# A change to a kernel

A Trainium2 kernel in Tile for eight cores. Each change is traced through the code before it is run; then its result is given, and at the end why.

## The inputs

From the reference program:

~~~python
D_MODEL = 1024
BATCH = 1
SEQ = 1024
DEPTH = 1
MEM_LEN = 256
EPS = 1e-6
SB_HEADS = 16
SB_HEAD_DIM = 64
SB_WIDTH = SB_HEADS * SB_HEAD_DIM
SB_BLOCK = 128
SSD_EXPAND = 2
SSD_INNER = SSD_EXPAND * D_MODEL
SSD_HEAD_DIM = 64
SSD_HEADS = SSD_INNER // SSD_HEAD_DIM
SSD_GROUPS = 4
SSD_HEADS_PER_GROUP = SSD_HEADS // SSD_GROUPS
SSD_STATE = 128
SSD_CONV = 4
SSD_CHUNK = 128
SSD_CONV_DIM = SSD_INNER + 2 * SSD_GROUPS * SSD_STATE
MEM_HEADS = 4
MEM_HEAD_DIM = 256
MEM_WIDTH = MEM_HEADS * MEM_HEAD_DIM
N_BRANCHES = 3
D_FF = 4 * D_MODEL
IN_SIZES = (3 * SB_WIDTH, SSD_INNER, SSD_CONV_DIM, SSD_HEADS, MEM_WIDTH, N_BRANCHES * D_MODEL)
D_IN_PROJ = int(sum(IN_SIZES))
SPLIT_POINTS = tuple(int(v) for v in np.cumsum(IN_SIZES)[:-1])
kernel_name = "hybrid_gated_stickbreak_ssd_memxattn_block"
_drawn_inputs = setup_float32
def setup_float32(seed: int = 0) -> dict:
    key = jax.random.key(0)
    ks = jax.random.split(key, 24)
    nrm = jax.random.normal
    f32 = jnp.float32
    def gain(k, n):
        return 1.0 + 0.05 * nrm(k, (DEPTH, n), f32)
    dt0 = jnp.exp(jax.random.uniform(ks[6], (DEPTH, SSD_HEADS), f32, minval=np.log(1e-3), maxval=np.log(1e-1)))
    dt_bias = dt0 + jnp.log(-jnp.expm1(-dt0))
    return {
        "x": nrm(ks[0], (BATCH, SEQ, D_MODEL), f32),
        "mem": nrm(ks[1], (BATCH, MEM_LEN, D_MODEL), f32),
        "norm_mix_pre": gain(ks[2], D_MODEL),
        "w_in": nrm(ks[3], (DEPTH, D_MODEL, D_IN_PROJ), f32) * D_MODEL ** -0.5,
        "conv_w": nrm(ks[4], (DEPTH, SSD_CONV, SSD_CONV_DIM), f32) * SSD_CONV ** -0.5,
        "conv_b": 0.02 * nrm(ks[5], (DEPTH, SSD_CONV_DIM), f32),
        "dt_bias": dt_bias,
        "a_log": jnp.log(jax.random.uniform(ks[7], (DEPTH, SSD_HEADS), f32, minval=1.0, maxval=16.0)),
        "d_skip": 1.0 + 0.1 * nrm(ks[8], (DEPTH, SSD_HEADS), f32),
        "ssd_norm": gain(ks[9], SSD_INNER),
        "norm_mem": gain(ks[10], D_MODEL),
        "w_mem_kv": nrm(ks[11], (DEPTH, D_MODEL, 2 * MEM_WIDTH), f32) * D_MODEL ** -0.5,
        "w_sb_out": nrm(ks[12], (DEPTH, SB_WIDTH, D_MODEL), f32) * SB_WIDTH ** -0.5,
        "w_ssd_out": nrm(ks[13], (DEPTH, SSD_INNER, D_MODEL), f32) * SSD_INNER ** -0.5,
        "w_mem_out": nrm(ks[14], (DEPTH, MEM_WIDTH, D_MODEL), f32) * MEM_WIDTH ** -0.5,
        "w_o": nrm(ks[15], (DEPTH, D_MODEL, D_MODEL), f32) * D_MODEL ** -0.5,
        "norm_mix_post": gain(ks[16], D_MODEL),
        "norm_mlp_pre": gain(ks[17], D_MODEL),
        "w_up": nrm(ks[18], (DEPTH, D_MODEL, D_FF), f32) * D_MODEL ** -0.5,
        "w_down": nrm(ks[19], (DEPTH, D_FF, D_MODEL), f32) * D_FF ** -0.5,
        "norm_mlp_post": gain(ks[20], D_MODEL),
    }
def setup_float32(seed=0):
    import zlib
    import numpy as np
    out = dict(_drawn_inputs(seed))
    spreads = {}
    factors = {'conv_b': 16.615, 'norm_mem': 8.0, 'd_skip': 7.632, 'ssd_norm': 8.0}
    for name, (base, spread) in spreads.items():
        noise = np.random.default_rng([zlib.crc32(name.encode()), seed]).standard_normal(out[name].shape)
        drawn = base * np.exp(spread * noise) if base else spread * noise
        out[name] = __import__('jax').numpy.asarray(drawn.astype(out[name].dtype))
    for name, factor in factors.items():
        out[name] = (out[name] * factor).astype(out[name].dtype)
    return out
def setup_inputs():
    return {k: jnp.asarray(v).astype(jnp.bfloat16) for k, v in setup_float32(0).items()}
~~~

## The kernel

This version passes the check below. Parts that the changes do not touch are left out, as marked.

~~~python
import contextlib
import concourse.bass as bass
from concourse import mybir
BF = mybir.dt.bfloat16
F32 = mybir.dt.float32
AF = mybir.ActivationFunctionType
OP = mybir.AluOpType
AX = mybir.AxisListType
EPS = 1e-6
ALL = [list(range(8))]
def input_shard_spec():
    return {}
def kernel(tc, ins, outs):
    nc = tc.nc
    out = outs[0]
    x = ins["x"][0]
    w_in = ins["w_in"][0].rearrange("(k p) c -> p k c", p=128)
    w_kv = ins["w_mem_kv"][0].rearrange("(k p) c -> p k c", p=128)
    w_sb = ins["w_sb_out"][0].rearrange("(k p) c -> p k c", p=128)
    w_ssd = ins["w_ssd_out"][0].rearrange("(k p) c -> p k c", p=128)
    w_mo = ins["w_mem_out"][0].rearrange("(k p) c -> p k c", p=128)
    w_o = ins["w_o"][0].rearrange("(k p) c -> p k c", p=128)
    w_up = ins["w_up"][0].rearrange("(k p) c -> p k c", p=128)
    w_down = ins["w_down"][0].rearrange("(k p) c -> p k c", p=128)
    pid = nc.sync.partition_id()
    gid = pid // 2
    V, S, G, T = nc.vector, nc.scalar, nc.gpsimd, nc.tensor
    def mm(o, lhsT, rhs, start, stop):
        return T.matmul(o, lhsT, rhs, start=start, stop=stop, skip_group_check=True)
    with tc.sbuf_pool(name="cst", bufs=1) as cst, tc.sbuf_pool(name="act", bufs=1) as act, tc.sbuf_pool(name="tmp", bufs=2) as tmp, \
            tc.sbuf_pool(name="wbig", bufs=8) as wbig, tc.psum_pool(name="ps", bufs=7) as psp, \
            tc.psum_pool(name="pa", bufs=1) as pap, nc.allow_low_precision(reason="bf16 activations"), \
            nc.allow_non_contiguous_dma(reason="slices"), contextlib.ExitStack() as est:
        def bank(dt=F32):
            t = psp.tile([128, 512] if dt == F32 else [128, 1024], dt, tag="b", name="bank")
            return t
        def s2(name, shape=(128, 1024), dt=BF):
            return act.tile(list(shape), dt, name=name, tag="s2", bufs=13)
        xt = []
        def xload(t, eng):
            xi = s2(f"x{t}")
            eng.dma_start(out=xi[:], in_=x[t * 128:(t + 1) * 128, :])
            xt.append(xi)
        def wslot(cols, name):
            return wbig.tile([128, 8, cols], BF, name=name, tag="w")
        def wload(w, c0, cols, off, src=None):
            nc.sync.dma_start(out=w[:, :, c0:c0 + cols], in_=(src if src is not None else w_in)[:, :, bass.ds(off, cols)])
        prow = cst.tile([40, 128], BF, name="prow")
        xload(0, nc.sync)
        nc.scalar.dma_start(out=prow[0:8, :], in_=ins["norm_mix_pre"][0].rearrange("(r c) -> r c", c=128))
        nc.scalar.dma_start(out=prow[8:16, :], in_=ins["norm_mem"][0].rearrange("(r c) -> r c", c=128))
# ... lines 52 to 68 stand in the diff
        wload(wx, 384, 128, 7680 + gid * 128)
        crow = cst.tile([20, 128], BF, name="crow")
        cw = ins["conv_w"][0]
        cb = ins["conv_b"]
# ... lines 73 to 94 stand in the diff
        gpost = cst.tile([128, 1024], BF, name="gpost")
        gmlp = cst.tile([128, 1024], BF, name="gmlp")
        nc.sync.dma_start(out=gpost[:], in_=ins["norm_mix_post"][0].partition_broadcast(128))
        nc.sync.dma_start(out=gmlp[:], in_=ins["norm_mlp_post"][0].partition_broadcast(128))
        def a2a(dst, src):
            with tc.collective(replica_groups=ALL, shared_outs=[dst], sems=1) as cc:
                cc.remote_dma_broadcast_einops(dst, src, remote_sem=cc.sems[0], rearrange="R p S f -> S p R f")
                cc.wait_inc(cc.sems[0], 16, acquire=[dst])
        chunks = {}
        def big(key, src, shape):
            w = wbig.tile(shape, BF, name="wchunk", tag="w")
            nc.sync.dma_start(out=w[:], in_=src)
            chunks[key] = w
        ident = cst.tile([128, 128], BF, name="ident")
        V.memset(ident[:], 1.0)
        tri = cst.tile([128, 128], BF, name="tri")
        V.memset(tri[:], 1.0)
        tril = cst.tile([128, 128], BF, name="tril")
        V.memset(tril[:], 1.0)
        ones = cst.tile([128, 128], BF, name="ones")
        V.memset(ones[:], 1.0)
        umat = cst.tile([128, 128], BF, name="umat")
        V.memset(umat[:], 1.0)
        G.affine_select(out=ident[:], in_=ident[:], compare_op=OP.is_equal, fill=0.0, base=0,
                        pattern=[[-1, 128]], channel_multiplier=1)
        G.affine_select(out=tri[:], in_=tri[:], compare_op=OP.is_ge, fill=0.0, base=0,
                        pattern=[[1, 128]], channel_multiplier=-1)
        G.affine_select(out=tril[:], in_=tril[:], compare_op=OP.is_gt, fill=0.0, base=0,
                        pattern=[[1, 128]], channel_multiplier=-1)
        G.affine_select(out=umat[:], in_=umat[:], compare_op=OP.is_gt, fill=0.0, base=0,
                        pattern=[[-1, 128]], channel_multiplier=1)
        nones = cst.tile([128, 128], BF, name="nones")
        V.memset(nones[:], -1.0)
        ntri = cst.tile([128, 128], BF, name="ntri")
        V.tensor_scalar(ntri[:], tril[:], 1.0, None, op0=OP.subtract)
        nhalf = cst.tile([128, 16], F32, name="nhalf")
        V.memset(nhalf[:], -0.5)
        epsc = cst.tile([128, 1], F32, name="epsc")
        V.memset(epsc[:], EPS)
        prm = cst.tile([128, 64], F32, name="prm")
        pp = bank(BF)
# ... lines 136 to 141 stand in the diff
            G.tensor_scalar(r[:], ms, EPS, None, op0=OP.add)
            G.tensor_tensor(r[:], r[:], nhalf[:, 0:n], op=OP.pow)
            return r
        def norm_T(src, dst, gain, i):
            junk = tmp.tile([128, 1024], BF, name="junk", tag="junk", bufs=1)
            ms = tmp.tile([128, 1], F32, name="ms", tag="ms")
            S.activation(junk[:], src[:], AF.Square, scale=1.0 / 32.0, accum_out=ms[:])
            r = rstd_pool(ms[:], 1, "n")
            un = tmp.tile([128, 1024], BF, name="un", tag="un")
            V.tensor_scalar(un[:], src[:], r[:], None, op0=OP.mult)
            p = bank(BF)
            for k in range(8):
                T.transpose(p[:, k * 128:(k + 1) * 128], un[:, k * 128:(k + 1) * 128], ident[:])
            V.tensor_tensor(dst, p[:].rearrange("p (k t) -> p k t", k=8),
# ... lines 156 to 208 stand in the diff
            for w, dst, sc in ((wk, kT, 1.0), (wq, qT, 0.125)):
                p = bank()
# ... lines 211 to 225 stand in the diff
        for ch in (1, 0):
            ya = yacc[0] if ch == 1 else pap.tile([128, 512], F32, name="yacc1", tag="ya")
            first = [True, True]
            for kb in range(4 * ch + 3, -1, -1):
                q0 = max(kb * 128, ch * 512)
                n = (ch + 1) * 512 - q0
                o = q0 - ch * 512
                diag = kb >= 4 * ch
                for i in range(2):
                    sl = slice(64 * i, 64 * i + 64)
                    z = bank()
                    mm(z[:, 0:n], kT[sl, kb * 128:(kb + 1) * 128], qT[sl, q0:q0 + n], True, True)
                    e = tmp.tile([128, 512], BF, name="e", tag="e", bufs=4)
                    S.activation(e[:, 0:n], z[:, 0:n], AF.Exp)
                    V.tensor_scalar(e[:, 0:n], e[:, 0:n], 2.0 ** 50, None, op0=OP.min)
                    ll = e
                    S.activation(ll[:, 0:n], e[:, 0:n], AF.Ln, bias=1.0)
                    V.tensor_tensor(ll[:, 0:n], z[:, 0:n], ll[:, 0:n], op=OP.max)
                    if diag:
                        G.tensor_tensor(ll[:, 0:128], ll[:, 0:128], tril[:], op=OP.mult)
                    last = kb == 4 * ch + 3
                    nc_ = n - 128 if diag else n
                    mm(z[:, 0:n], ntri[:], ll[:, 0:n], False, nc_ == 0)
                    c = carry[i]
                    if nc_ > 0:
                        mm(z[:, n - nc_:n], nones[:], c[:, q0 + n - nc_:q0 + n], False, True)
                    if kb > 0:
                        if nc_ > 0:
                            V.tensor_tensor(c[:, q0 + n - nc_:q0 + n], c[:, q0 + n - nc_:q0 + n],
                                            ll[:, n - nc_:n], op=OP.add)
# ... lines 256 to 283 stand in the diff
        de = tmp.tile([128, 32], F32, name="de")
        S.activation(de[:], dtf, AF.Exp)
        V.tensor_scalar(de[:], de[:], 2.0 ** 50, None, op0=OP.min)
        S.activation(dt[:], de[:], AF.Ln, bias=1.0)
        V.tensor_tensor(dt[:], dt[:], dtf, op=OP.max)
        na = cst.tile([128, 4], F32, name="na")
        S.activation(na[:], alg[:], AF.Exp)
        V.tensor_scalar(na[:], na[:], -1.0, None, op0=OP.mult)
        V.tensor_tensor(da[:].rearrange("p (c h) -> p c h", c=8), dt[:].rearrange("p (c h) -> p c h", c=8),
                        na[:].unsqueeze(1).to_broadcast([128, 8, 4]), op=OP.mult)
        p = bank()
        mm(p[:, 0:32], tri[:], da[:], True, False)
        mm(p[:, 32:64], umat[:], da[:], False, False)
# ... lines 297 to 302 stand in the diff
            for cc in range(4):
                c = c2 * 4 + cc
                mm(p[:, cc * 128:(cc + 1) * 128], xc[:, 2, c * 128:(c + 1) * 128],
                   xc[:, 3, c * 128:(c + 1) * 128], cc == 0, cc == 3)
            V.tensor_tensor(cbm[:, c2 * 4:c2 * 4 + 4, :], p[:].rearrange("p (a b) -> p a b", a=4),
                            tri[:].unsqueeze(1).to_broadcast([128, 4, 128]), op=OP.mult)
        dcol = cst.tile([128, 2], F32, name="dcol")
        dsv = dsk[:].rearrange("p (t i) -> p t i", t=2)
        V.tensor_copy(dcol[0:64, :], dsv[0:64, :, 0])
        V.tensor_copy(dcol[64:128, :], dsv[64:128, :, 1])
        ddg = cst.tile([128, 2, 128], BF, name="ddg")
        for i in range(2):
            V.tensor_scalar(ddg[:, i, :], ident[:], dcol[:, i:i + 1], None, op0=OP.mult)
        xdt = act.tile([128, 8, 256], BF, name="xdt", tag="xdt")
        xe = act.tile([128, 8, 256], BF, name="xe", tag="xe")
        bt = s2("bt", (128, 8, 128))
        for c2 in range(4):
            p = bank(BF)
            for cc in range(2):
                for j in range(3):
                    c = 2 * c2 + cc
                    T.transpose(p[:, cc * 384 + j * 128: cc * 384 + (j + 1) * 128],
                                xc[:, j, c * 128:(c + 1) * 128], ident[:])
            for cc in range(2):
                c = 2 * c2 + cc
                V.tensor_tensor(xdt[:, c, :].rearrange("p (h d) -> p h d", h=4),
                                p[:, cc * 384:cc * 384 + 256].rearrange("p (h d) -> p h d", h=4),
                                dt[:, 4 * c:4 * c + 4].unsqueeze(2).to_broadcast([128, 4, 64]), op=OP.mult)
                G.tensor_tensor(xe[:, c, :].rearrange("p (h d) -> p h d", h=4),
                                xdt[:, c, :].rearrange("p (h d) -> p h d", h=4),
                                ex[:, 1, c, :].unsqueeze(2).to_broadcast([128, 4, 64]), op=OP.mult)
            S.activation(bt[:, 2 * c2:2 * c2 + 2, :],
                         p[:, 0:768].rearrange("p (c a) -> p c a", c=2)[:, :, 256:384], AF.Copy)
        hst = act.tile([128, 256], F32, name="hst")
        V.memset(hst[:], 0.0)
        hy = act.tile([128, 2, 8, 256], BF, name="hy", tag="xr")
        hb, yg = hy[:, 0, :, :], hy[:, 1, :, :]
        for c in range(7):
            p = bank()
            mm(p[:, 0:256], bt[:, c, :], xe[:, c, :], True, True)
            V.tensor_tensor(hst[:].rearrange("p (h d) -> p h d", h=4), hst[:].rearrange("p (h d) -> p h d", h=4),
                            ex[:, 2, c, :].unsqueeze(2).to_broadcast([128, 4, 64]), op=OP.mult)
# ... lines 345 to 363 stand in the diff
                V.tensor_tensor(yt[:].rearrange("p (h d) -> p h d", h=4),
                                p[:, 256:512].rearrange("p (h d) -> p h d", h=4),
                                ex[:, 0, c, :].unsqueeze(2).to_broadcast([128, 4, 64]), op=OP.mult)
                V.tensor_tensor(yt[:], yt[:], p[:, 0:256], op=OP.add)
                V.tensor_tensor(yg[:, c, :], yt[:], zs[:, c, :], op=OP.mult)
            else:
# ... lines 370 to 411 stand in the diff
        for g in range(4):
            S.activation(junk[:, 0:512], ssr[:, 2 * g:2 * g + 2, :].rearrange("p a b -> p (a b)"), AF.Square,
                         scale=512.0 ** -0.5, accum_out=msg[:, g:g + 1])
        rg = rstd_pool(msg[:], 4, "g")
        for g in range(4):
            V.tensor_scalar(ssr[:, 2 * g:2 * g + 2, :], ssr[:, 2 * g:2 * g + 2, :], rg[:, g:g + 1], None, op0=OP.mult)
        for h in range(2):
            p = bank(BF)
            for j in range(8):
                s = h * 4 + j // 2
                T.transpose(p[:, j * 128:(j + 1) * 128], ssr[:, s, (j % 2) * 128:(j % 2 + 1) * 128], ident[:])
            V.tensor_tensor(sst[:, h * 8:h * 8 + 8, :], p[:].rearrange("p (a b) -> p a b", a=8),
                            g_ssd[:, h * 8:h * 8 + 8].unsqueeze(2).to_broadcast([128, 8, 128]), op=OP.mult)
        gc = gr[:].rearrange("p a b -> p (a b)")
        def gate(b, h):
            return gc[:, b * 1024 + h * 512:b * 1024 + h * 512 + 512]
        mg = act.tile([128, 1024], F32, name="mg", tag="xe")
        mgb = s2("mgb", (128, 1024))
        for h in range(2):
            big(("mo", h), w_mo[:, :, h * 512:(h + 1) * 512], [128, 8, 512])
        for h in range(2):
            for kk in range(2):
                big(("sd", h, kk), w_ssd[:, kk * 8:kk * 8 + 8, h * 512:(h + 1) * 512], [128, 8, 512])
        for h in range(2):
            big(("sb", h), w_sb[:, :, h * 512:(h + 1) * 512], [128, 8, 512])
        for h in range(2):
            hs = slice(h * 512, (h + 1) * 512)
            p = bank()
            for k in range(8):
                mm(p[:], ymT[:, k, :], chunks[("mo", h)][:, k, :], k == 0, k == 7)
            V.tensor_tensor(mg[:, hs], p[:], gate(2, h), op=OP.mult)
        for h in range(2):
            hs = slice(h * 512, (h + 1) * 512)
            p = bank()
            for k in range(16):
                mm(p[:], sst[:, k, :], chunks[("sd", h, k // 8)][:, k % 8, :], k == 0, k == 15)
            tt = tmp.tile([128, 512], F32, name="tt", tag="tt")
            V.tensor_tensor(tt[:], p[:], gate(1, h), op=OP.mult)
            G.tensor_tensor(mg[:, hs], mg[:, hs], tt[:], op=OP.add)
        for h in range(2):
            hs = slice(h * 512, (h + 1) * 512)
            p = bank()
            for k in range(8):
                mm(p[:], sbr[:, k, :], chunks[("sb", h)][:, k, :], k == 0, k == 7)
            tt = tmp.tile([128, 512], F32, name="tt", tag="tt")
            V.tensor_tensor(tt[:], p[:], gate(0, h), op=OP.mult)
            V.tensor_tensor(mgb[:, hs], mg[:, hs], tt[:], op=OP.add)
        def transp8(src, dst, gain):
            p = bank(BF)
            for k in range(8):
                T.transpose(p[:, k * 128:(k + 1) * 128], src[:, k * 128:(k + 1) * 128], ident[:])
            if gain is None:
                V.tensor_copy(dst[:, 0:4, :], p[:, 0:512].rearrange("p (a b) -> p a b", a=4))
                S.activation(dst[:, 4:8, :], p[:, 512:1024].rearrange("p (a b) -> p a b", a=4), AF.Copy)
            else:
                V.tensor_tensor(dst[:], p[:].rearrange("p (a b) -> p a b", a=8),
                                gain.unsqueeze(2).to_broadcast([128, 8, 128]), op=OP.mult)
        def rstd_act(ms, scale, nm):
            r = tmp.tile([128, 1], F32, name="ra_" + nm)
            S.activation(r[:], ms, AF.Ln, scale=scale, bias=epsc[:])
            S.activation(r[:], r[:], AF.Exp, scale=-0.5)
            return r
        mgT = s2("mgT", (128, 8, 128))
        transp8(mgb, mgT, None)
        for h in range(2):
            big(("o", h), w_o[:, :, h * 512:(h + 1) * 512], [128, 8, 512])
        ms2 = tmp.tile([128, 2], F32, name="ms2")
        po = []
        for h in range(2):
            p = bank()
            for k in range(8):
                mm(p[:], mgT[:, k, :], chunks[("o", h)][:, k, :], k == 0, k == 7)
            jk = tmp.tile([128, 1024], BF, name="jk", tag="junk", bufs=1)
            S.activation(jk[:, 0:512], p[:], AF.Square, scale=1.0 / 32, accum_out=ms2[:, h:h + 1])
            po.append(p)
        V.tensor_tensor(ms2[:, 0:1], ms2[:, 0:1], ms2[:, 1:2], op=OP.add)
        rm = rstd_act(ms2[:, 0:1], 1.0, "m")
        h1 = act.tile([128, 1024], F32, name="h1", tag="mT")
        h1b = s2("h1b", (128, 1024))
        for h in range(2):
            hs = slice(h * 512, (h + 1) * 512)
            V.scalar_tensor_tensor(h1[:, hs], po[h][:], rm[:], gpost[:, hs], op0=OP.mult, op1=OP.mult)
            V.tensor_tensor(h1b[:, hs], h1[:, hs], xo[:, hs], op=OP.add)
            G.tensor_tensor(h1[:, hs], h1[:, hs], xo[:, hs], op=OP.add)
        u2 = s2("u2", (128, 8, 128))
        transp8(h1b, u2, g_mlp)
        ms3 = tmp.tile([128, 1], F32, name="ms3")
        junk2 = tmp.tile([128, 1024], BF, name="junk2", tag="junk", bufs=1)
        S.activation(junk2[:], h1[:], AF.Square, scale=1.0 / 32, accum_out=ms3[:])
        c2_ = tmp.tile([128, 1], F32, name="c2_")
        V.tensor_scalar(c2_[:], ms3[:], EPS, None, op0=OP.add)
        V.reciprocal(c2_[:], c2_[:])
        c4_ = tmp.tile([128, 1], F32, name="c4_")
        V.tensor_tensor(c4_[:], c2_[:], c2_[:], op=OP.mult)
        ht = act.tile([128, 32, 128], BF, name="ht", tag="xc")
# ... lines 507 to 510 left out
        for j in range(8):
            w = chunks[("up", j)]
            p = bank()
            for q in range(4):
                for k in range(8):
                    mm(p[:, q * 128:(q + 1) * 128], w[:, k, q * 128:(q + 1) * 128], u2[:, k, :],
                       q == 0 and k == 0, k == 7)
            rl = tmp.tile([128, 512], F32, name="rl", tag="rl")
            S.activation(rl[:], p[:], AF.Relu)
            V.tensor_tensor(ht[:, j * 4:j * 4 + 4, :].rearrange("p a b -> p (a b)"), rl[:], rl[:], op=OP.mult)
        pd = [bank(), bank()]
        for j in range(8):
            w = chunks[("dn", j)]
            for q in range(4):
                k = j * 4 + q
                for h in range(2):
                    mm(pd[h][:], ht[:, k, :], w[:, q, h * 512:(h + 1) * 512], k == 0, k == 31)
        ms4 = tmp.tile([128, 2], F32, name="ms4")
        for h in range(2):
            jk = tmp.tile([128, 1024], BF, name="jk", tag="junk", bufs=1)
            S.activation(jk[:, 0:512], pd[h][:], AF.Square, scale=1.0 / 32, accum_out=ms4[:, h:h + 1])
        V.tensor_tensor(ms4[:, 0:1], ms4[:, 0:1], ms4[:, 1:2], op=OP.add)
        rf = rstd_act(ms4[:, 0:1], c4_[:], "f")
        V.tensor_tensor(rf[:], rf[:], c2_[:], op=OP.mult)
        fo = s2("fo")
        for h in range(2):
            hs = slice(h * 512, (h + 1) * 512)
            tt = tmp.tile([128, 512], F32, name="tt", tag="tt")
            V.scalar_tensor_tensor(tt[:], pd[h][:], rf[:], gmlp[:, hs], op0=OP.mult, op1=OP.mult)
            V.tensor_tensor(fo[:, hs], tt[:], h1[:, hs], op=OP.add)
        foa = act.tile([128, 8, 1024], BF, name="foa", tag="uT")
        with tc.collective(replica_groups=ALL, shared_outs=[foa[:]], sems=1) as cc:
            cc.remote_dma_broadcast_einops(foa[:], fo[:], remote_sem=cc.sems[0], repeat="R p f -> S p R f")
            cc.wait_inc(cc.sems[0], 16, acquire=[foa[:]])
        for t in range(8):
            (nc.sync if t % 2 == 0 else nc.scalar).dma_start(out=out[0, t * 128:(t + 1) * 128, :], in_=foa[:, t, :])
~~~

## The check

Each version is built for the chip and then run in the instruction-level simulator with its race detector on. The run must end, and the outputs must be finite and agree with the reference within bounds. A version can fail by a data race, a semaphore race, a deadlock, NaN or inf, wrong values, a read of memory that it has not written, or a refusal by the build. The simulator fills memory that was never written with NaN and refuses most reads of bytes that still belong to an earlier tile. Tile gives a tile its slot at its first write; tiles of one tag take their slots in the order in which the code first writes them, while other ready work may be reordered; a deadlock over slots is found when the kernel is built.

## Change 1, to the kernel above

~~~diff
--- before.py
+++ after.py
@@ -52,17 +52,30 @@
         nc.scalar.dma_start(out=prow[16:24, :], in_=ins["norm_mlp_pre"][0].rearrange("(r c) -> r c", c=128))
         nc.scalar.dma_start(out=prow[24:40, :], in_=ins["ssd_norm"][0].rearrange("(r c) -> r c", c=128))
         xload(1, nc.sync)
+        wqk = wslot(384, "wqk")
+        wload(wqk, 128, 128, 1024 + pid * 128)
+        wload(wqk, 0, 128, pid * 128)
+        xload(2, nc.sync)
+        xload(3, nc.sync)
         wv = wslot(388, "wvdz")
-        wload(wv, 132, 256, 3072 + pid * 256)
         wload(wv, 0, 128, 2048 + pid * 128)
+        for t in range(4, 8):
+            xload(t, nc.sync)
         wload(wv, 128, 4, 8192 + pid * 4)
-        xload(2, nc.sync)
-        wg = wslot(384, "wg")
-        wload(wg, 0, 384, 9248 + pid * 384)
-        for t in range(3, 8):
-            xload(t, nc.sync)
+        wq, wk, wmq = wqk[:, :, 0:128], wqk[:, :, 128:256], wqk[:, :, 256:384]
         dtb = cst.tile([128, 4], BF, name="dtb")
         nc.sync.dma_start(out=dtb[:], in_=ins["dt_bias"][0, bass.ds(pid * 4, 4)].partition_broadcast(128))
+        alg = cst.tile([128, 4], BF, name="alg")
+        nc.sync.dma_start(out=alg[:], in_=ins["a_log"][0, bass.ds(pid * 4, 4)].partition_broadcast(128))
+        me = []
+        for t in range(2):
+            mi = s2(f"mem{t}")
+            nc.sync.dma_start(out=mi[:], in_=ins["mem"][0, t * 128:(t + 1) * 128, :])
+            me.append(mi)
+        wkk = wslot(256, "wkk")
+        wload(wkk, 0, 128, pid * 128, w_kv)
+        wload(wkk, 128, 128, 1024 + pid * 128, w_kv)
+        wload(wqk, 256, 128, 8224 + pid * 128)
         wx = wslot(512, "wx")
         wload(wx, 0, 256, 5120 + pid * 256)
         wload(wx, 256, 128, 7168 + gid * 128)
@@ -73,22 +86,10 @@
         for i, off in enumerate((pid * 256, pid * 256 + 128, 2048 + gid * 128, 2560 + gid * 128)):
             nc.sync.dma_start(out=crow[4 * i:4 * i + 4, :], in_=cw[:, bass.ds(off, 128)])
             nc.sync.dma_start(out=crow[16 + i:17 + i, :], in_=cb[:, bass.ds(off, 128)])
-        wqk = wslot(384, "wqk")
-        wload(wqk, 0, 128, pid * 128)
-        wload(wqk, 128, 128, 1024 + pid * 128)
-        wload(wqk, 256, 128, 8224 + pid * 128)
-        wq, wk, wmq = wqk[:, :, 0:128], wqk[:, :, 128:256], wqk[:, :, 256:384]
-        me = []
-        for t in range(2):
-            mi = s2(f"mem{t}")
-            nc.sync.dma_start(out=mi[:], in_=ins["mem"][0, t * 128:(t + 1) * 128, :])
-            me.append(mi)
-        wkk = wslot(256, "wkk")
-        wload(wkk, 0, 128, pid * 128, w_kv)
-        wload(wkk, 128, 128, 1024 + pid * 128, w_kv)
-        alg = cst.tile([128, 4], BF, name="alg")
+        wload(wv, 132, 256, 3072 + pid * 256)
+        wg = wslot(384, "wg")
+        wload(wg, 0, 384, 9248 + pid * 384)
         dsk = cst.tile([128, 4], BF, name="dsk")
-        nc.sync.dma_start(out=alg[:], in_=ins["a_log"][0, bass.ds(pid * 4, 4)].partition_broadcast(128))
         nc.sync.dma_start(out=dsk[:], in_=ins["d_skip"][0, bass.ds(pid * 4, 4)].partition_broadcast(128))
         xo = act.tile([128, 1024], BF, name="xo")
         nc.sync.dma_start(out=xo[:], in_=x[bass.ds(pid * 128, 128), :])
@@ -136,6 +137,14 @@
         T.transpose(pp[:, 0:40], prow[:], ident[0:40, 0:40])
         V.tensor_copy(prm[:, 0:40], pp[:, 0:40])
         g_mix, g_mem, g_mlp, g_ssd = prm[:, 0:8], prm[:, 8:16], prm[:, 16:24], prm[:, 24:40]
+        exps, silus = [], []
+        def switch(name, before):
+            pre = S.preload_act_table_set(name)
+            for i in before:
+                tc.add_manual_dep(pre.ins, i.ins.name, mybir.DependencyInfo(
+                    mybir.DependencyClass.NoSync, mybir.DependencyReason.DATA), reason="table set")
+            est.enter_context(tc.issue_after(pre.ins))
+        switch("natural_log_exp_and_others", [])
         uT = act.tile([128, 8, 1024], BF, name="uT", tag="uT")
         def rstd_pool(ms, n, nm):
             r = tmp.tile([128, n], F32, name="rs_" + nm, tag="rs_" + nm)
@@ -156,53 +165,6 @@
                             gain.unsqueeze(2).to_broadcast([128, 8, 128]), op=OP.mult)
         for t in range(8):
             norm_T(xt[t], uT[:, :, t * 128:(t + 1) * 128], g_mix, t)
-        vt = s2("vt", (128, 8, 128))
-        dtr = act.tile([128, 8, 4], F32, name="dtr")
-        zs = act.tile([128, 8, 256], BF, name="zs")
-        ga = act.tile([128, 8, 384], BF, name="ga", tag="ga")
-        last_silu = []
-        for t in range(8):
-            p = bank()
-            for k in range(8):
-                mm(p[:, 0:388], uT[:, k, t * 128:(t + 1) * 128], wv[:, k, :], k == 0, k == 7)
-            last_silu.append(S.activation(zs[:, t, :], p[:, 132:388], AF.Silu))
-            V.tensor_copy(vt[:, t, :], p[:, 0:128])
-            V.tensor_tensor(dtr[:, t, :], p[:, 128:132], dtb[:], op=OP.add)
-            p = bank()
-            for k in range(8):
-                mm(p[:, 0:384], uT[:, k, t * 128:(t + 1) * 128], wg[:, k, :], k == 0, k == 7)
-            th = tmp.tile([128, 384], BF, name="th", tag="th")
-            last_silu.append(S.activation(th[:], p[:, 0:384], AF.Tanh, scale=0.5))
-            V.tensor_scalar(ga[:, t, :], th[:], 0.5, 0.5, op0=OP.mult, op1=OP.add)
-        gr = act.tile([128, 8, 384], BF, name="gr")
-        a2a(gr[:], ga[:])
-        pp = bank(BF)
-        T.transpose(pp[:, 0:20], crow[:], ident[0:20, 0:20])
-        V.tensor_copy(prm[:, 40:60], pp[:, 0:20])
-        dg = cst.tile([128, 16, 128], BF, name="dg")
-        for i in range(16):
-            V.tensor_scalar(dg[:, i, :], ident[:], prm[:, 40 + i:41 + i], None, op0=OP.mult)
-        xr = act.tile([128, 4, 1027], BF, name="xr", tag="xr")
-        V.memset(xr[:, :, 0:3], 0.0)
-        xc = act.tile([128, 4, 1024], BF, name="xc", tag="xc")
-        wl = [wx[:, :, j * 128:(j + 1) * 128] for j in range(4)]
-        for h in range(2):
-            for j in range(4):
-                p = bank()
-                for k in range(8):
-                    mm(p[:], wl[j][:, k, :], uT[:, k, h * 512:(h + 1) * 512], k == 0, k == 7)
-                V.tensor_copy(xr[:, j, 3 + h * 512:3 + (h + 1) * 512], p[:])
-            for j in range(4):
-                p = bank()
-                for w in range(4):
-                    mm(p[:], dg[:, j * 4 + w, :], xr[:, j, w + h * 512:w + h * 512 + 512], w == 0, w == 3)
-                last_silu.append(
-                    S.activation(xc[:, j, h * 512:(h + 1) * 512], p[:], AF.Silu, bias=prm[:, 56 + j:57 + j]))
-        pre = S.preload_act_table_set("natural_log_exp_and_others")
-        for i in last_silu:
-            tc.add_manual_dep(pre.ins, i.ins.name, mybir.DependencyInfo(
-                mybir.DependencyClass.NoSync, mybir.DependencyReason.DATA), reason="table set")
-        est.enter_context(tc.issue_after(pre.ins))
         qT = s2("qT")
         kT = s2("kT")
         for h in (1, 0):
@@ -211,15 +173,14 @@
                 for k in range(8):
                     mm(p[:], w[:, k, :], uT[:, k, h * 512:(h + 1) * 512], k == 0, k == 7)
                 V.tensor_scalar(dst[:, h * 512:(h + 1) * 512], p[:], sc, None, op0=OP.mult)
-        qa = s2("qa", (128, 8, 128))
-        for h in (0, 1):
-            p = bank()
-            for k in range(8):
-                mm(p[:], wmq[:, k, :], uT[:, k, h * 512:(h + 1) * 512], k == 0, k == 7)
-            V.tensor_scalar(qa[:, h * 4:h * 4 + 4, :], p[:].rearrange("p (a b) -> p a b", a=4), 1.0 / 16, None,
-                            op0=OP.mult)
-        qr = s2("qr", (128, 8, 128))
-        a2a(qr[:], qa[:])
+        vt = s2("vt", (128, 8, 128))
+        dtr = act.tile([128, 8, 4], F32, name="dtr")
+        for t in range(7, -1, -1):
+            p = bank()
+            for k in range(8):
+                mm(p[:, 0:132], uT[:, k, t * 128:(t + 1) * 128], wv[:, k, 0:132], k == 0, k == 7)
+            V.tensor_copy(vt[:, t, :], p[:, 0:128])
+            V.tensor_tensor(dtr[:, t, :], p[:, 128:132], dtb[:], op=OP.add)
         ysb = s2("ysb", (128, 8, 128))
         carry = [s2(f"carry{i}") for i in range(2)]
         yacc = [pap.tile([128, 512], F32, name=f"yacc{0}", tag="ya")]
@@ -256,28 +217,14 @@
                         if diag:
                             G.tensor_copy(c[:, q0:q0 + 128], ll[:, 0:128])
                     wt = tmp.tile([128, 512], BF, name="wt", tag="wt", bufs=4)
-                    S.activation(wt[:, 0:n], z[:, 0:n], AF.Exp)
+                    exps.append(S.activation(wt[:, 0:n], z[:, 0:n], AF.Exp))
                     if diag:
                         G.tensor_tensor(wt[:, 0:128], wt[:, 0:128], tril[:], op=OP.mult)
                     mm(ya[sl, o:512], vt[:, kb, 64 * i:64 * i + 64], wt[:, 0:n], first[i], kb == 0)
                     first[i] = False
             V.tensor_copy(ysb[:, 4 * ch:4 * ch + 4, :], ya[:].rearrange("p (c t) -> p c t", c=4))
-        mT = act.tile([128, 8, 256], BF, name="mT", tag="mT")
-        for t in range(2):
-            norm_T(me[t], mT[:, :, t * 128:(t + 1) * 128], g_mem, t)
-        kvm = act.tile([128, 512], BF, name="kvm")
-        p = bank()
-        for k in range(8):
-            mm(p[:, 0:256], wkk[:, k, 0:128], mT[:, k, :], k == 0, False)
-        for t in range(2):
-            for k in range(8):
-                mm(p[:, 256 + t * 128:384 + t * 128], mT[:, k, t * 128:(t + 1) * 128], wkk[:, k, 128:256], False,
-                   k == 7)
-        V.tensor_copy(kvm[:], p[:])
-        kva = act.tile([128, 8, 512], BF, name="kva", tag="uT")
-        with tc.collective(replica_groups=ALL, shared_outs=[kva[:]], sems=1) as cc:
-            inc = cc.remote_dma_broadcast_einops(kva[:], kvm[:], remote_sem=cc.sems[0], repeat="R p f -> S p R f")
-            cc.wait_inc(cc.sems[0], 16, acquire=[kva[:]])
+        sbr = s2("sbr", (128, 8, 128))
+        a2a(sbr[:], ysb[:])
         dt = act.tile([128, 32], F32, name="dt")
         da = act.tile([128, 32], BF, name="da")
         dtf = dtr[:].rearrange("p c h -> p (c h)")
@@ -297,6 +244,103 @@
         mm(p[:, 64:96], ones[:], da[:], False, True)
         ex = act.tile([128, 3, 8, 4], F32, name="ex")
         S.activation(ex[:].rearrange("p a c h -> p (a c h)"), p[:, 0:96], AF.Exp)
+        dec = act.tile([128, 8, 4, 128], BF, name="dec")
+        for c in range(8):
+            dtri = tmp.tile([128, 4, 128], BF, name="dtri", tag="dtri")
+            V.tensor_tensor(dtri[:], tri[:].unsqueeze(1).to_broadcast([128, 4, 128]),
+                            da[:, 4 * c:4 * c + 4].unsqueeze(2).to_broadcast([128, 4, 128]), op=OP.mult)
+            p = bank()
+            mm(p[:], umat[:], dtri[:].rearrange("p a b -> p (a b)"), True, True)
+            exps.append(S.activation(dec[:, c, :, :].rearrange("p a b -> p (a b)"), p[:], AF.Exp))
+        qa = s2("qa", (128, 8, 128))
+        for h in (0, 1):
+            p = bank()
+            for k in range(8):
+                mm(p[:], wmq[:, k, :], uT[:, k, h * 512:(h + 1) * 512], k == 0, k == 7)
+            V.tensor_scalar(qa[:, h * 4:h * 4 + 4, :], p[:].rearrange("p (a b) -> p a b", a=4), 1.0 / 16, None,
+                            op0=OP.mult)
+        qr = s2("qr", (128, 8, 128))
+        a2a(qr[:], qa[:])
+        mT = act.tile([128, 8, 256], BF, name="mT", tag="mT")
+        for t in range(2):
+            norm_T(me[t], mT[:, :, t * 128:(t + 1) * 128], g_mem, t)
+        kvm = act.tile([128, 512], BF, name="kvm")
+        p = bank()
+        for k in range(8):
+            mm(p[:, 0:256], wkk[:, k, 0:128], mT[:, k, :], k == 0, False)
+        for t in range(2):
+            for k in range(8):
+                mm(p[:, 256 + t * 128:384 + t * 128], mT[:, k, t * 128:(t + 1) * 128], wkk[:, k, 128:256], False,
+                   k == 7)
+        V.tensor_copy(kvm[:], p[:])
+        kva = act.tile([128, 8, 512], BF, name="kva", tag="xc")
+        with tc.collective(replica_groups=ALL, shared_outs=[kva[:]], sems=1) as cc:
+            inc = cc.remote_dma_broadcast_einops(kva[:], kvm[:], remote_sem=cc.sems[0], repeat="R p f -> S p R f")
+            cc.wait_inc(cc.sems[0], 16, acquire=[kva[:]])
+        pr = s2("pr", (128, 4, 256))
+        nmx = tmp.tile([128, 4], F32, name="nmx")
+        sm = tmp.tile([128, 4], F32, name="sm")
+        for h2 in range(2):
+            p = bank()
+            for hh in range(2):
+                h = 2 * h2 + hh
+                for j in range(2):
+                    mm(p[:, hh * 256:(hh + 1) * 256], qr[:, 2 * h + j, :], kva[:, 2 * h + j, 0:256],
+                       hh == 0 and j == 0, j == 1)
+            V.tensor_reduce(nmx[:, 2 * h2:2 * h2 + 2], p[:].rearrange("p (a b) -> p a b", a=2), axis=AX.X, op=OP.max)
+            V.tensor_scalar(nmx[:, 2 * h2:2 * h2 + 2], nmx[:, 2 * h2:2 * h2 + 2], -1.0, None, op0=OP.mult)
+            for hh in range(2):
+                h = 2 * h2 + hh
+                exps.append(S.activation(pr[:, h, :], p[:, hh * 256:(hh + 1) * 256], AF.Exp, bias=nmx[:, h:h + 1],
+                                         accum_out=sm[:, h:h + 1]))
+        V.reciprocal(sm[:], sm[:])
+        V.tensor_tensor(pr[:], pr[:], sm[:].unsqueeze(2).to_broadcast([128, 4, 256]), op=OP.mult)
+        prT = s2("prT", (128, 8, 128))
+        p = bank(BF)
+        for h in range(4):
+            for j in range(2):
+                T.transpose(p[:, (2 * h + j) * 128:(2 * h + j + 1) * 128], pr[:, h, j * 128:(j + 1) * 128], ident[:])
+        V.tensor_copy(prT[:].rearrange("p a b -> p (a b)"), p[:])
+        ymT = s2("ymT", (128, 8, 128))
+        for h2 in range(2):
+            p = bank()
+            for q in range(4):
+                s = h2 * 4 + q
+                h = s // 2
+                for j in range(2):
+                    mm(p[:, q * 128:(q + 1) * 128], kva[:, s, 256 + j * 128:384 + j * 128], prT[:, 2 * h + j, :],
+                       q == 0 and j == 0, j == 1)
+            V.tensor_copy(ymT[:, h2 * 4:h2 * 4 + 4, :], p[:].rearrange("p (a b) -> p a b", a=4))
+        pp = bank(BF)
+        T.transpose(pp[:, 0:20], crow[:], ident[0:20, 0:20])
+        V.tensor_copy(prm[:, 40:60], pp[:, 0:20])
+        dg = cst.tile([128, 16, 128], BF, name="dg")
+        for i in range(16):
+            V.tensor_scalar(dg[:, i, :], ident[:], prm[:, 40 + i:41 + i], None, op0=OP.mult)
+        xr = act.tile([128, 4, 1027], BF, name="xr", tag="xr")
+        V.memset(xr[:, :, 0:3], 0.0)
+        xc = act.tile([128, 4, 1024], BF, name="xc", tag="xc")
+        wl = [wx[:, :, j * 128:(j + 1) * 128] for j in range(4)]
+        for h in range(2):
+            for j in range(4):
+                p = bank()
+                for k in range(8):
+                    mm(p[:], wl[j][:, k, :], uT[:, k, h * 512:(h + 1) * 512], k == 0, k == 7)
+                V.tensor_copy(xr[:, j, 3 + h * 512:3 + (h + 1) * 512], p[:])
+        switch("silu_and_others", exps)
+        for h in range(2):
+            for j in (2, 3, 0, 1):
+                p = bank()
+                for w in range(4):
+                    mm(p[:], dg[:, j * 4 + w, :], xr[:, j, w + h * 512:w + h * 512 + 512], w == 0, w == 3)
+                silus.append(
+                    S.activation(xc[:, j, h * 512:(h + 1) * 512], p[:], AF.Silu, bias=prm[:, 56 + j:57 + j]))
+        zs = act.tile([128, 8, 256], BF, name="zs")
+        for t in range(8):
+            p = bank()
+            for k in range(8):
+                mm(p[:, 0:256], uT[:, k, t * 128:(t + 1) * 128], wv[:, k, 132:388], k == 0, k == 7)
+            silus.append(S.activation(zs[:, t, :], p[:, 0:256], AF.Silu))
         cbm = s2("cbm", (128, 8, 128))
         for c2 in range(2):
             p = bank()
@@ -345,19 +389,12 @@
             V.tensor_tensor(hst[:], hst[:], p[:, 0:256], op=OP.add)
             G.tensor_copy(hb[:, c + 1, :], hst[:])
         for c in range(8):
-            dtri = tmp.tile([128, 4, 128], BF, name="dtri", tag="dtri")
-            dec = tmp.tile([128, 4, 128], BF, name="dec", tag="dec", bufs=3)
-            V.tensor_tensor(dtri[:], tri[:].unsqueeze(1).to_broadcast([128, 4, 128]),
-                            da[:, 4 * c:4 * c + 4].unsqueeze(2).to_broadcast([128, 4, 128]), op=OP.mult)
-            p = bank()
-            mm(p[:], umat[:], dtri[:].rearrange("p a b -> p (a b)"), True, True)
-            S.activation(dec[:].rearrange("p a b -> p (a b)"), p[:], AF.Exp)
-            V.tensor_tensor(dec[:], dec[:], cbm[:, c, :].unsqueeze(1).to_broadcast([128, 4, 128]), op=OP.mult)
+            V.tensor_tensor(dec[:, c, :, :], dec[:, c, :, :], cbm[:, c, :].unsqueeze(1).to_broadcast([128, 4, 128]), op=OP.mult)
             p = bank()
             for i in range(2):
                 mm(p[:, i * 128:(i + 1) * 128], xc[:, i, c * 128:(c + 1) * 128], ddg[:, i, :], i == 0, False)
             for h in range(4):
-                mm(p[:, h * 64:(h + 1) * 64], dec[:, h, :], xdt[:, c, h * 64:(h + 1) * 64], False, False)
+                mm(p[:, h * 64:(h + 1) * 64], dec[:, c, h, :], xdt[:, c, h * 64:(h + 1) * 64], False, False)
             if c > 0:
                 mm(p[:, 256:512], xc[:, 3, c * 128:(c + 1) * 128], hb[:, c, :], False, True)
                 yt = tmp.tile([128, 256], F32, name="yt", tag="yt")
@@ -370,42 +407,17 @@
                 V.tensor_tensor(yg[:, c, :], p[:, 0:256], zs[:, c, :], op=OP.mult)
         ssr = act.tile([128, 8, 256], BF, name="ssr")
         a2a(ssr[:], yg)
-        sbr = s2("sbr", (128, 8, 128))
-        a2a(sbr[:], ysb[:])
-        pr = s2("pr", (128, 4, 256))
-        nmx = tmp.tile([128, 4], F32, name="nmx")
-        sm = tmp.tile([128, 4], F32, name="sm")
-        for h2 in range(2):
-            p = bank()
-            for hh in range(2):
-                h = 2 * h2 + hh
-                for j in range(2):
-                    mm(p[:, hh * 256:(hh + 1) * 256], qr[:, 2 * h + j, :], kva[:, 2 * h + j, 0:256],
-                       hh == 0 and j == 0, j == 1)
-            V.tensor_reduce(nmx[:, 2 * h2:2 * h2 + 2], p[:].rearrange("p (a b) -> p a b", a=2), axis=AX.X, op=OP.max)
-            V.tensor_scalar(nmx[:, 2 * h2:2 * h2 + 2], nmx[:, 2 * h2:2 * h2 + 2], -1.0, None, op0=OP.mult)
-            for hh in range(2):
-                h = 2 * h2 + hh
-                S.activation(pr[:, h, :], p[:, hh * 256:(hh + 1) * 256], AF.Exp, bias=nmx[:, h:h + 1],
-                             accum_out=sm[:, h:h + 1])
-        V.reciprocal(sm[:], sm[:])
-        V.tensor_tensor(pr[:], pr[:], sm[:].unsqueeze(2).to_broadcast([128, 4, 256]), op=OP.mult)
-        prT = s2("prT", (128, 8, 128))
-        p = bank(BF)
-        for h in range(4):
-            for j in range(2):
-                T.transpose(p[:, (2 * h + j) * 128:(2 * h + j + 1) * 128], pr[:, h, j * 128:(j + 1) * 128], ident[:])
-        V.tensor_copy(prT[:].rearrange("p a b -> p (a b)"), p[:])
-        ymT = s2("ymT", (128, 8, 128))
-        for h2 in range(2):
-            p = bank()
-            for q in range(4):
-                s = h2 * 4 + q
-                h = s // 2
-                for j in range(2):
-                    mm(p[:, q * 128:(q + 1) * 128], kva[:, s, 256 + j * 128:384 + j * 128], prT[:, 2 * h + j, :],
-                       q == 0 and j == 0, j == 1)
-            V.tensor_copy(ymT[:, h2 * 4:h2 * 4 + 4, :], p[:].rearrange("p (a b) -> p a b", a=4))
+        ga = act.tile([128, 8, 384], BF, name="ga", tag="ga")
+        gr = act.tile([128, 8, 384], BF, name="gr")
+        for t in range(8):
+            p = bank()
+            for k in range(8):
+                mm(p[:, 0:384], uT[:, k, t * 128:(t + 1) * 128], wg[:, k, :], k == 0, k == 7)
+            th = tmp.tile([128, 384], BF, name="th", tag="th")
+            silus.append(S.activation(th[:], p[:, 0:384], AF.Tanh, scale=0.5))
+            G.tensor_scalar(ga[:, t, :], th[:], 0.5, 0.5, op0=OP.mult, op1=OP.add)
+        a2a(gr[:], ga[:])
+        switch("natural_log_exp_and_others", silus)
         sst = act.tile([128, 16, 128], BF, name="sst", tag="xdt")
         msg = tmp.tile([128, 4], F32, name="msg")
         junk = tmp.tile([128, 1024], BF, name="junk", tag="junk", bufs=1)
~~~

### Trace

1. The diff, hunk by hunk.
- Loads: reordered. First writes on tag "w" become wqk, wv, wkk, wx, wg (5 of 8 slots); on "s2", x0..x7, mem0, mem1 (10 of 13). wqk and wv are filled by separate DMAs.
- `switch` with lists `exps` and `silus`; the first switch precedes the norms.
- The vt/zs/ga loop is split three ways. vt and dtr use `wv[:, :, 0:132]`, with t from 7 to 0. The convolution moves later.
- `a2a(sbr[:], ysb[:])` moves to directly after stick-breaking.
- `dec` becomes an `act` tile [128, 8, 4, 128]. The memory branch moves before the convolution, and kva changes tag from "uT" to "xc".
- The conv Silu and zs follow switch 2. The ga loop follows `a2a(ssr[:], yg)`, with its affine on `G`. Then comes switch 3.

2. Are all loaded bytes written before use? wq and wk read wqk columns 0:256, filled by the two early DMAs. wmq reads 256:384, filled by `wload(wqk, 256, 128, 8224 + pid * 128)`, earlier in the code than qa. wv has 0:128, 128:132 and 132:388, which is 388 columns. wkk has two halves of 128; wx has 256+128+128; wg has 384. alg, dsk, dtb and crow all keep DMAs ahead of their readers. Every byte has a writer under the same name.

3. s2 slots. After 10 loads, kT, qT and vt take slots 11 to 13. The carries then need released x slots; x0 dies at its norm, which needs no later s2 tile. Live during attention: mem0, mem1, kT, qT, vt, two carries, ysb, so 8. Next come sbr, qa, qr, pr, prT, ymT, cbm, bt. Before mem0 and mem1 are released the live set is at most mem0, mem1, sbr, qa, qr plus the dying attention tiles, with every x freed: 5+6 = 11. Holding mem longer fits 13.

4. Single-slot tags. "xc" is now kva, xc, ht, each 8192 B. kva has no earlier occupant. xc's first write is the Silu, and it must follow kva's last readers, `mm(p[:, q * 128:(q + 1) * 128], kva[:, s, 256 + j * 128...`. Do those readers need xc? They need kva and prT only, both earlier in the code, so there is no cycle. Could a late remote write fall on xc? `cc.wait_inc(cc.sems[0], 16, acquire=[kva[:]])` precedes the kva reads. "uT" is now uT then foa. uT's last reader is the ga matmul, well before fo exists, and `shared_outs=[foa[:]]` declares the destination to the collective, whose peers wait for ready signals. "xr" remains xr then hy; both conv halves finish before hb is written.

5. Space. `dec` costs 8·4·128·2 = 8192 B and the removed tmp tag gave back 3·1024 = 3072, so growth is 5120 B. The printed tiles, padded to 32 B:
- cst: 512 (prow, crow) + 96 + 4096 (gpost, gmlp) + 1792 + 64 + 32 + 256 + 4096 (dg) + 64 + 512 = 11,520.
- act: s2 26,624; uT 16,384; dtr 128; zs 4096; ga and gr 12,288; xr 8224; xc 8192; xo 2048; mT 4096; kvm 1024; dt, da, ex 576; xdt and xe 8192; ssr 4096; hst 1024; dec 8192. Sum 105,184.
- tmp: junk 2048, un 4096, e 4096, wt 4096, de 256, dtri 2048, th 1536, yt 2048, tt 4096, rl 4096, and thirteen small tags at 64 = 832. Sum 29,248.
- wbig: 8·8192 = 65,536.
Total 211,488 B. The Trainium skill gives about 208 KiB usable on trn2. The margin is about 1,300 B: tight, but it fits. The four omitted lines 507 to 510 cannot be counted; the later wchunk use and the "w" tag are already at their slot size if those lines keep 8192 B chunks.

6. Can the table switches form a cycle? Pre2 waits for `exps`: wt, dec and pr, all traced before it. Pre3 waits for `silus`: conv, zs and th, all traced before it. `issue_after` sends edges only from later ACT work back to a switch. Pre1 has an empty list. Every edge runs backward in code order.

7. Are some Exps outside `exps`? de, dt, na and ex are among them. de, dt and na feed da, which feeds dec, so they precede pre2. `ex` has no such chain and could issue after the silu load. The Trainium skill says a compiler pass puts a load before each activation that needs one, so this costs time and not values. The same covers Tanh if the silu set lacks it.

8. PSUM. vt uses p[:, 0:132], zs p[:, 0:256], ga p[:, 0:384]; each group starts with `k == 0` in its own bank. The three kvm groups share a bank with one `start`, on disjoint columns, so the later groups find clear bits and overwrite. dec uses one whole bank per c. Could conv banks wait on each other? xr's 8 banks are drained by `V.tensor_copy`, with no pre2 behind them. Conv banks wait for pre2, which waits for pr, whose banks were taken earlier. Seven slots suffice.

9. Conv numbers. xr for both halves is written first. h=0, w=0 reads columns 0..511, with 0..2 from the memset; h=0, w=3 reads 3..514; h=1, w=3 reads 515..1026, the last column. Reordering j to (2, 3, 0, 1) leaves bias index 56+j and dg index j*4+w right.

10. Attention inputs. The first trip is ch=1, kb=7, which reads kT 896..1023, qT 896..1023 and vt[:, 7]. vt is made from t=7 downward, and all eight exist before kb=0. The carry copies precede the adds as printed.

11. dec in place. For c=0 to 7, `exps.append(S.activation(dec[:, c, :, :]...` writes slice c; later `V.tensor_tensor(dec[:, c, :, :], dec[:, c, :, :], cbm...` multiplies it, and the matmul reads `dec[:, c, h, :]`. It is bf16 before and after, so the rounding is the same. da is written before dtri reads it.

12. Collectives. The order is sbr, qr, kva, ssr, gr, foa on every core. Does any one need a later one? sbr needs ysb; qr needs wmq; kva needs mem; ssr needs zs, xc and dec, and through pre2 it needs qr and kva, which are earlier. gr needs ga. The removed blocks reappear whole with their waits, since `a2a` carries its own `wait_inc`.

13. `G.tensor_scalar(ga[:, t, :], th[:], 0.5, 0.5, ...)` has SBUF on both sides, which GpSimd may access. The th slot is ordered by Tile's tracking.

14. Weight chunks. mo0, mo1 and sd(0,0) take slots 6 to 8; the rest wait for wqk, wkk, wv, wx and wg, whose last readers are PE matmuls before any chunk is consumed. None of those readers needs a later sync DMA.

15. Weighing. No fault was found. The riskiest new access is xc's first write over kva in slot "xc", closed by the order kva readers, then Silu, together with `cc.wait_inc(cc.sems[0], 16, acquire=[kva[:]])`. The remaining doubt is the margin of about 1,300 B and the set name "silu_and_others", which the Trainium skill does not list. The forecast is a pass.

Verdict before the run: it passes the check (chance of passing: 77 in 100).

### Result

The version passed the check.

## Why change 1 passed

A near version deadlocked:

~~~text
concourse.bass_interp.DeadlockException: Deadlock detected!
Tile wchunk_1643 (needed by I-1644, InstDMACopy from kernel.py::107) is waiting for a slot of tag 'w' of pool 'wbig' (bufs=8); all of that tag's slots are held by wchunk_1633, wchunk_1635, wchunk_1637, wchunk_1639, wchunk_1641, wg_167, wvdz_130, wx_153.
Tile kva_988 (needed by I-989, InstRemoteDMABroadcastHostgenTriggerAnt from kernel.py::277) is waiting for a slot of tag 'uT' of pool 'act' (bufs=1); all of that tag's slots are held by uT_204.
If the tiles on a line above must be live at the same time, raise bufs= for their tag or give some of them another tag.
[cut]
~~~

From that version to this one:

~~~diff
--- before.py
+++ after.py
@@ -274,5 +274,5 @@
                    k == 7)
         V.tensor_copy(kvm[:], p[:])
-        kva = act.tile([128, 8, 512], BF, name="kva", tag="uT")
+        kva = act.tile([128, 8, 512], BF, name="kva", tag="xc")
         with tc.collective(replica_groups=ALL, shared_outs=[kva[:]], sems=1) as cc:
             inc = cc.remote_dma_broadcast_einops(kva[:], kvm[:], remote_sem=cc.sems[0], repeat="R p f -> S p R f")
~~~

The fragile place is which single-slot tag `kva` takes. In "uT" its occupant is `uT`, and this change leaves three reads of `uT` after `kva` in the code: the convolution inputs, `zs` and `ga`. A slot frees only when all its readers are done. The `ga` and `zs` banks, tag "b", are first written after the `pr` banks, and those matmuls read `kva`. `zs` and the convolution Silus also follow `switch("silu_and_others", exps)`, and `exps` includes the `pr` Exps. So `kva` would wait for readers that wait for `kva`.

The near version's message says this: `kva_988` waits for tag 'uT', held by `uT_204`. The line on `wchunk_1643` is likely a consequence: `wx`, `wvdz` and `wg` feed those same stalled matmuls and, with five chunks, hold all eight slots.

Here `kva` has `tag="xc"`. It is that slot's first occupant among the printed lines, and the next, `xc`, waits only for `kva` readers, none of which needs `xc`. The starting kernel used "uT" safely because every read of `uT` stood before `kva`.

The rule comes from the message, with the code's order of first writes. The near version gave no program to run; the result given for this version is the simulator's, not a chip's.

The trace in hindsight. The forecast was right. Step 4 decided it: "kva has no earlier occupant" and "They need kva and prT only, both earlier in the code, so there is no cycle." It did not name what the old tag "uT" would have caused, but it checked both sides of the new slot. One detail is false: step 7 counts `dt` among the Exps, but `S.activation(dt[:], de[:], AF.Ln, bias=1.0)` is an Ln; its order before the second switch holds all the same. Recounted, step 5 gives 11,520 + 105,184 + 29,248 + 65,536 = 211,488 B, about 1,300 B under about 212,800; it set aside left-out lines 507 to 510. The pass settles that the space fits and that the build accepts `silu_and_others`.

To carry over. When readers of a single-slot tile move later in the code, check each tile that shares its tag: a tile first written after it and before those readers must not be needed by them, through PSUM bank order or a table-switch edge.
